# A change to a kernel

A Trainium2 kernel in Tile for eight cores. Each change is traced through the code before it is run; then its result is given, and at the end why.

## The inputs

From the reference program:

~~~python
D_MODEL = 2048
BATCH = 1
SEQ = 256
DEPTH = 1
N_ATTN_HEADS = 8
ATTN_HEAD_DIM = 128
ATTN_WIDTH = N_ATTN_HEADS * ATTN_HEAD_DIM
Q_BLOCK = 128
LRU_WIDTH = D_MODEL // 2
LRU_BLOCKS = 8
LRU_BLOCK = LRU_WIDTH // LRU_BLOCKS
CONV_WIDTH = 4
LRU_C = 8.0
D_FF = ((8 * D_MODEL // 3 + 255) // 256) * 256
N_MOD = 9
EPS = 1e-6
IN_WIDTHS = (ATTN_WIDTH, ATTN_WIDTH, ATTN_WIDTH, LRU_WIDTH, LRU_WIDTH, D_MODEL, D_MODEL)
IN_TOTAL = sum(IN_WIDTHS)
IN_SPLITS = tuple(int(s) for s in np.cumsum(IN_WIDTHS)[:-1])
kernel_name = "hybrid_stickbreak_rglru_macaron_adaln"
_drawn_inputs = setup_float32
def setup_float32(seed: int = 0) -> dict:
    key = jax.random.key(0)
    ks = jax.random.split(key, 24)
    f32 = jnp.float32
    def nrm(k, shape, std):
        return jax.random.normal(k, shape, f32) * std
    u = jax.random.uniform(ks[13], (DEPTH, LRU_WIDTH), f32, 0.9, 0.999)
    a0 = u ** (1.0 / LRU_C)
    lam = jnp.log(a0) - jnp.log1p(-a0)
    return {
        "x": nrm(ks[0], (BATCH, SEQ, D_MODEL), 1.0),
        "c": nrm(ks[1], (BATCH, D_MODEL), 1.0),
        "w_ada": nrm(ks[2], (DEPTH, D_MODEL, N_MOD * D_MODEL), 0.5 * D_MODEL ** -0.5),
        "b_ada": nrm(ks[3], (DEPTH, N_MOD * D_MODEL), 0.01),
        "norm_ffn1": 1.0 + nrm(ks[4], (DEPTH, D_MODEL), 0.01),
        "w_ffn1_in": nrm(ks[5], (DEPTH, D_MODEL, 2 * D_FF), D_MODEL ** -0.5),
        "w_ffn1_out": nrm(ks[6], (DEPTH, D_FF, D_MODEL), D_FF ** -0.5),
        "norm_mix": 1.0 + nrm(ks[7], (DEPTH, D_MODEL), 0.01),
        "w_in": nrm(ks[8], (DEPTH, D_MODEL, IN_TOTAL), D_MODEL ** -0.5),
        "conv_w": nrm(ks[9], (DEPTH, CONV_WIDTH, LRU_WIDTH), CONV_WIDTH ** -0.5),
        "conv_b": nrm(ks[10], (DEPTH, LRU_WIDTH), 0.01),
        "w_rg_gate": nrm(ks[11], (DEPTH, LRU_BLOCKS, LRU_BLOCK, LRU_BLOCK), LRU_BLOCK ** -0.5),
        "b_rg_gate": nrm(ks[12], (DEPTH, LRU_WIDTH), 0.01),
        "w_in_gate": nrm(ks[14], (DEPTH, LRU_BLOCKS, LRU_BLOCK, LRU_BLOCK), LRU_BLOCK ** -0.5),
        "b_in_gate": nrm(ks[15], (DEPTH, LRU_WIDTH), 0.01),
        "lru_lambda": lam,
        "w_branch_attn": nrm(ks[16], (DEPTH, ATTN_WIDTH, D_MODEL), ATTN_WIDTH ** -0.5),
        "w_branch_lru": nrm(ks[17], (DEPTH, LRU_WIDTH, D_MODEL), LRU_WIDTH ** -0.5),
        "w_out": nrm(ks[18], (DEPTH, D_MODEL, D_MODEL), D_MODEL ** -0.5),
        "norm_ffn2": 1.0 + nrm(ks[19], (DEPTH, D_MODEL), 0.01),
        "w_ffn2_in": nrm(ks[20], (DEPTH, D_MODEL, 2 * D_FF), D_MODEL ** -0.5),
        "w_ffn2_out": nrm(ks[21], (DEPTH, D_FF, D_MODEL), D_FF ** -0.5),
        "norm_final": 1.0 + nrm(ks[22], (D_MODEL,), 0.01),
    }
def setup_float32(seed=0):
    import zlib
    import numpy as np
    out = dict(_drawn_inputs(seed))
    spreads = {}
    factors = {'b_ada': 5.525,
     'norm_ffn1': 8.0,
     'norm_mix': 8.0,
     'conv_b': 8.0,
     'w_rg_gate': 2.8,
     'b_rg_gate': 64.0,
     'b_in_gate': 59.212,
     'norm_ffn2': 56.606,
     'norm_final': 31.828}
    for name, (base, spread) in spreads.items():
        noise = np.random.default_rng([zlib.crc32(name.encode()), seed]).standard_normal(out[name].shape)
        drawn = base * np.exp(spread * noise) if base else spread * noise
        out[name] = __import__('jax').numpy.asarray(drawn.astype(out[name].dtype))
    for name, factor in factors.items():
        out[name] = (out[name] * factor).astype(out[name].dtype)
    return out
def setup_inputs():
    return {k: jnp.asarray(v).astype(jnp.bfloat16) for k, v in setup_float32(0).items()}
~~~

## The kernel

This version passes the check below. Lines that stand in the diff are not repeated here, as marked.

~~~python
from concourse import mybir
import concourse.bass as bass
from concourse.masks import make_lower_triangular, make_upper_triangular
F32 = mybir.dt.float32
BF = mybir.dt.bfloat16
U16 = mybir.dt.uint16
ALU = mybir.AluOpType
ACT = mybir.ActivationFunctionType
ET = mybir.EngineType
D = 2048
NT = 256
DFF = 5632
FC = 704
# ... lines 14 to 20 stand in the diff
    nc = tc.nc
    V, S, T, G, SP = nc.vector, nc.scalar, nc.tensor, nc.gpsimd, nc.sync
    pid = SP.partition_id()
# ... lines 24 to 53 stand in the diff
        wp = es.enter_context(tc.tile_pool(name="wp", bufs=1))
        acc = es.enter_context(tc.tile_pool(name="acc", bufs=6, space=bass.MemoryType.PSUM))
        mis = es.enter_context(tc.tile_pool(name="mis", bufs=2, space=bass.MemoryType.PSUM))
        es.enter_context(tc.manual_schedule(engines={ET.PE, ET.SP, ET.Pool, ET.Activation, ET.DVE}))
        def sb(name, shape, dt=F32, tag=None, bufs=1):
            if tag is None:
                return pool.tile(shape, dt, name=name)
            return pool.tile(shape, dt, name=name, tag=tag, bufs=bufs)
        def w8(name, shape):
            return wp.tile(shape, BF, name=name, tag="w8", bufs=4)
        def wslot(name, shape, tag, dt=BF):
            return wp.tile(shape, dt, name=name, tag=tag, bufs={"finA": 4, "finB": 4, "fout": 6, "wa": 6}[tag])
        def pacc(name, shape=(128, 512), dt=F32):
            return acc.tile(list(shape), dt, name=name, tag="acc", bufs=6)
        def pmis(name, shape=(128, 512), dt=F32):
            return mis.tile(list(shape), dt, name=name, tag="mis", bufs=2)
        shg = [sb(f"shg{i}", [128, 8, 2], BF) for i in range(3)]
        ey = [sb(f"ey{t}", [128, 8, 272], BF) for t in range(2)]
        rv = [sb(f"rv{t}", [128, 8, 256], BF) for t in range(2)]
        ya, yl = rv
        em = [sb(f"em{t}", [128, 8, 256], BF) for t in range(2)]
        hx = [sb(f"hx{t}", [128, 8, 256], BF) for t in range(2)]
        hg = rv + em + hx
        stg = [sb(f"stg{i}", [128, 8, 2]) for i in range(3)]
        cc = es.enter_context(tc.collective(
            replica_groups=GROUP,
            shared_outs=[t[:] for t in shg + ey + hg + stg],
            sems=26,
        ))
        semi = iter(range(26))
        def xchg(dst, src, repeat=None, rearrange=None):
            s = cc.sems[next(semi)]
            if repeat:
                inc = cc.remote_dma_broadcast_einops(dst, src, remote_sem=s, repeat=repeat)
            else:
                inc = cc.remote_dma_broadcast_einops(dst, src, remote_sem=s, rearrange=rearrange)
            cc.wait_inc(s, inc, acquire=[dst])
        AG = "R p f -> S p R f"
        A2A = "R p S f -> S p R f"
        vcc = sb("vcc", [16, 128], BF)
        SP.dma_start(out=vcc[:], in_=ins["c"][0].rearrange("(k d) -> k d", d=128))
        vb = sb("vb", [20, 128], BF)
        S.dma_start(out=vb[0:18, :], in_=ins["b_ada"][0].rearrange("(m d) -> m d", d=D)[:, bass.ds(pida * 256, 256)].rearrange("m (t d) -> m t d", t=2))
        S.dma_start(out=vb[18:20, :], in_=ins["norm_ffn1"][0][bass.ds(pida * 256, 256)].rearrange("(t d) -> t d", t=2))
        vr = sb("vr", [14, 128], BF)
        def sload(out, in_):
            small.append(lambda: SP.dma_start(out=out, in_=in_))
        for i, n in enumerate(["norm_mix", "norm_ffn2"]):
            sload(vr[2 * i:2 * i + 2, :], ins[n][0][bass.ds(pid * 256, 256)].rearrange("(t d) -> t d", t=2))
        sload(vr[4:6, :], ins["norm_final"][bass.ds(pid * 256, 256)].rearrange("(t d) -> t d", t=2))
        sload(vr[6:10, :], ins["conv_w"][0][:, bass.ds(pid * 128, 128)])
# ... lines 105 to 154 stand in the diff
        G.affine_select(out=identf[:], in_=identf[:], compare_op=ALU.is_equal, fill=0.0, base=0, pattern=[[-1, 128]], channel_multiplier=1)
        ltri = sb("ltri", [128, 128])
        make_lower_triangular(nc, ltri[:], -1.0, diag=True)
        negm = sb("negm", [128, 128], BF)
        make_lower_triangular(nc, negm[:], -1e30, diag=True)
        mhalf = sb("mhalf", [128, 2])
        V.memset(mhalf[:], -0.5)
        nonesf = sb("nonesf", [128, 128])
        V.memset(nonesf[:], -1.0)
        onesf = sb("onesf", [128, 128])
        V.memset(onesf[:], 1.0)
        onesb = sb("onesb", [128, 128], BF)
        V.memset(onesb[:], 1.0)
        xrp = sb("xrp", [128, 259])
        V.memset(xrp[:, 0:3], 0.0)
        V.tensor_copy(ident[:], identf[:])
        warm = sb("warm", [128, 2])
        S.activation(warm[:], mhalf[:], ACT.Silu)
        pv = pmis("pv", [128, 36], BF)
        T.transpose(pv[:, 0:16], vcc[:], ident[0:16, 0:16])
        vT = sb("vT", [128, 64])
        cf = sb("cf", [128, 16])
        S.activation(cf[:], pv[:, 0:16], ACT.Silu)
        cact = sb("cact", [128, 16, 2], BF)
        V.tensor_copy(cact[:, :, 0], cf[:])
        V.tensor_sub(cact[:, :, 1], cf[:], cact[:, :, 0])
        def bada(m):
            return vT[:, 16 + 2 * m:18 + 2 * m]
        mods = sb("mods", [128, 18])
        def ada(m):
# ... lines 185 to 191 stand in the diff
        dg = sb("dg", [128, 2, 128])
        rstd = sb("rstd", [128, 256])
        def expand(cols, out, name):
            for u in range(2):
                V.tensor_scalar(out=dg[:, u, :], in0=identf[:], scalar1=cols[:, u:u + 1], scalar2=None, op0=ALU.mult)
            ps = pmis(name, (128, 256))
# ... lines 198 to 228 stand in the diff
        T.transpose(pv[:, 16:36], vb[:], ident[0:20, 0:20])
        V.tensor_copy(vT[:, 16:36], pv[:, 16:36])
        pxo = pmis("pxo", [128, 2, 256], BF)
        for t in range(2):
            for u in range(2):
                T.transpose(pxo[:, t, u * 128:(u + 1) * 128], xo[:, u, t * 128:(t + 1) * 128], ident[:])
        xTo = sb("xTo", [128, 2, 256], BF)
        S.copy(xTo[:], pxo[:])
        ada(1)
        a1 = sb("a1", [128, 2])
        V.scalar_tensor_tensor(out=a1[:], in0=mods[:, 2:4], scalar=1.0, in1=vT[:, 34:36], op0=ALU.add, op1=ALU.mult)
        pst = pacc("pstx", (128, 2))
        for t in range(2):
# ... lines 242 to 255 stand in the diff
            for p in range(0, n, 2):
                seq += [(i, a) for i in range(16 - tail, 16) for a in range(p, min(n, p + 2))]
            for i, a in seq:
                if mid and i == 13:
                    mid()
# ... lines 261 to 267 stand in the diff
            S.copy(b2[:, 2 * j + 1:2 * j + 2], psu[:, 256:257])
            ug = pool.tile([128, 256], F32, name=f"f2g{j}", tag="unsc", bufs=4)
            V.tensor_mul(ug[:], psg[:, 0:256], rstd[:])
            s = sil[j % 3]
            S.activation(s[:], ug[:], ACT.Silu, bias=b2[:, 2 * j:2 * j + 1])
# ... lines 273 to 286 stand in the diff
                    sent(j)
# ... lines 288 to 300 stand in the diff
            S.activation(sil[2][64:128, :], um[0:64, :], ACT.Silu, bias=b2[0:64, 10:11])
# ... lines 302 to 339 stand in the diff
        S.activation(spl[:, 0:1], vT[:, 63:64], ACT.Softplus, scale=-1.0)
        V.tensor_scalar(out=spl[:, 1:2], in0=spl[:, 0:1], scalar1=-4.0, scalar2=None, op0=ALU.mult)
        V.tensor_scalar(out=spl[:, 2:3], in0=spl[:, 0:1], scalar1=4.0, scalar2=None, op0=ALU.mult)
# ... lines 343 to 391 stand in the diff
            S.mul(bq[:, n:n + 1], pq[n][:, 256:257], sc)
            u = pool.tile([128, 256], F32, name=f"un{n}", tag="unsc", bufs=4)
            V.tensor_mul(u[:], pq[n][:, 0:256], rstd[:])
            return u
        def qkv_evac(n):
            sc = SCALE if n == 0 else 1.0
            u = unscale(n, sc)
            o = sb(f"qkv{n}", [128, 256], BF)
            S.activation(o[:], u[:], ACT.Identity, bias=bq[:, n:n + 1], scale=sc)
            return o
        tg = [sb(f"tg{n}", [128, 256], tag="tsig", bufs=4) for n in range(4)]
        def gate_evac(n):
            u = unscale(5 + n, 0.5)
# ... lines 405 to 413 stand in the diff
        u = unscale(3)
        S.activation(xrp[:, 3:259], u[:], ACT.Identity, bias=bq[:, 3:4])
        pz = pacc("pz", (128, 384))
        T.matmul(pz[:, 0:256], lhsT=kT[:, 0:128], rhs=qT[:], start=True, stop=False, skip_group_check=True)
        T.matmul(pz[:, 256:384], lhsT=kT[:, 128:256], rhs=qT[:, 128:256], start=False, stop=False, skip_group_check=True)
        T.matmul(pz[:, 0:128], lhsT=ident[:], rhs=negm[:], start=False, stop=False, skip_group_check=True)
        T.matmul(pz[:, 256:384], lhsT=ident[:], rhs=negm[:], start=False, stop=False, skip_group_check=True)
        spz = sb("spz", [128, 3, 128])
        S.activation(spz[:].rearrange("p a b -> p (a b)"), pz[:], ACT.Softplus)
        S.activation(warm[:], mhalf[:], ACT.Exp)
        xc = sb("xc", [128, 256])
        V.tensor_scalar(out=xc[:], in0=xrp[:, 0:256], scalar1=vT[:, 56:57], scalar2=vT[:, 60:61], op0=ALU.mult, op1=ALU.add)
        for j in range(1, 3):
            V.scalar_tensor_tensor(out=xc[:], in0=xrp[:, j:j + 256], scalar=vT[:, 56 + j:57 + j], in1=xc[:], op0=ALU.mult, op1=ALU.add)
        xcb = sb("xcb", [128, 256], BF)
        V.scalar_tensor_tensor(out=xcb[:], in0=xrp[:, 3:259], scalar=vT[:, 59:60], in1=xc[:], op0=ALU.mult, op1=ALU.add)
        mix_mm(4, (0, 1))
        ug = unscale(4)
        gx = sb("gx", [128, 256], tag="tlru", bufs=6)
        V.tensor_scalar(out=gx[:], in0=ug[:], scalar1=bq[:, 4:5], scalar2=None, op0=ALU.add)
        g2t = sb("g2t", [128, 256], tag="tlru", bufs=6)
        G.tensor_mul(g2t[:], gx[:], gx[:])
# ... lines 436 to 446 stand in the diff
        aa = sb("aa", [128, 256], tag="tlru", bufs=6)
# ... lines 448 to 453 stand in the diff
        wz = sb("wz", [128, 384], BF)
        S.activation(wz[:], pz[:], ACT.Exp)
        S.activation(g2t[:], g2t[:], ACT.Tanh, scale=0.7978845608028654)
        pvt = pmis("pvt", [128, 2, 128], BF)
        for b in range(2):
            T.transpose(pvt[:, b, :], vTt[:, b * 128:(b + 1) * 128], ident[:])
        vtok = sb("vtok", [128, 2, 128], BF)
        V.tensor_copy(vtok[:], pvt[:])
        V.scalar_tensor_tensor(out=xc[:], in0=gts[1][:], scalar=1.0, in1=xc[:], op0=ALU.add, op1=ALU.mult)
        t1 = sb("t1", [128, 256], tag="tlru", bufs=6)
        V.tensor_mul(t1[:], aa[:], aa[:])
        V.scalar_tensor_tensor(out=t1[:], in0=t1[:], scalar=1.0, in1=th[:], op0=ALU.add, op1=ALU.mult)
        S.activation(t1[:], t1[:], ACT.Sqrt)
        mix_mm(5, (0, 1))
        pya = pmis("pya", (128, 256))
        T.matmul(pya[:], lhsT=vtok[:, 0, :], rhs=wz[:, 0:256], start=True, stop=False, skip_group_check=True)
        T.matmul(pya[:, 128:256], lhsT=vtok[:, 1, :], rhs=wz[:, 256:384], start=False, stop=True, skip_group_check=True)
        yao = sb("yao", [128, 256], BF)
        V.tensor_copy(yao[:], pya[:])
        xchg(ya[:], yao[:], repeat=AG)
        S.activation(warm[:], mhalf[:], ACT.Silu)
        V.tensor_mul(xc[:], xc[:], t1[:])
        hl = sb("hl", [128, 256], tag="tlru", bufs=6)
# ... lines 477 to 484 stand in the diff
            gate_evac(n)
        mg = [sb(f"mg{t}", [128, 256], BF) for t in range(2)]
# ... lines 487 to 493 stand in the diff
        ada(5)
        g2h = sb("g2h", [128, 2])
# ... lines 496 to 534 stand in the diff
                ph = pmis("ph", (128, 2, 256))
                for u in range(2):
# ... lines 537 to 549 stand in the diff
                if u == 0 and k == 2:
# ... lines 551 to 557 stand in the diff
        ssf = sb("ssf", [128, 2, 2])
        for u in range(2):
            h3 = sb(f"h3{u}", [128, 256], tag="tsig", bufs=4)
            V.tensor_mul(h3[:], pso[u][:], g3b[:])
# ... lines 562 to 578 stand in the diff
~~~

## The check

Each version is built for the chip and then run in the instruction-level simulator with its race detector on. The run must end, and the outputs must be finite and agree with the reference within bounds. A version can fail by a data race, a semaphore race, a deadlock, NaN or inf, wrong values, a read of memory that it has not written, or a refusal by the build. The simulator fills memory that was never written with NaN and refuses most reads of bytes that still belong to an earlier tile. Tile gives a tile its slot at its first write; tiles of one tag take their slots in the order in which the code first writes them, while other ready work may be reordered; a deadlock over slots is found when the kernel is built. The race detector takes semaphore waits and drains, with what follows from them, as order. Queue order serves between TensorE's matmuls and transposes, except in the row-tile case below; on another engine it does not order a compute instruction's write after an earlier compute instruction's read, whatever the distance. It also counts as data races, when nothing orders them, two engines on one PSUM bank and 32-partition quadrant, reads included; two matmuls from different row tiles of one tiling mode into one bank and quadrant; and two Pool instructions in which different Q7 cores both read or both write the same 16 partitions, the cores being counted from each operand's start partition. A wait on an engine's compute instruction covers its earlier compute instructions. Most reads of SBUF or PSUM bytes last written under another tensor's name are refused, padding included.

## Change 1, to the kernel above

~~~diff
--- before.py
+++ after.py
@@ -14,7 +14,7 @@
 EPS = 1e-6
 GROUP = [list(range(8))]
 SCALE = 128 ** -0.5
-LIMIT = 1000000
+WINDOW = 2.7
 def input_shard_spec():
     return {}
 def kernel(tc, ins, outs):
@@ -24,30 +24,57 @@
     pida = S.partition_id()
     wdmas = []
     small = []
-    def wload(out, in_):
-        n = 2
-        for e in in_.shape:
-            n *= e
-        if n > 300000:
-            h = in_.shape[1] // 2
-            ix = (slice(None),) * (len(in_.shape) - 2)
-            wload(out[(slice(None), slice(0, h)) + ix], in_[(slice(None), slice(0, h)) + ix])
-            wload(out[(slice(None), slice(h, 2 * h)) + ix], in_[(slice(None), slice(h, 2 * h)) + ix])
-            return
+    tiles = {}
+    stream = []
+    state = {"hold": None}
+    def issue(out, in_, cost):
         d = SP.dma_start(out=out, in_=in_)
+        def after(dep, why):
+            tc.add_manual_dep(d.ins, dep.ins.name, mybir.DependencyInfo(mybir.DependencyClass.Sync, mybir.DependencyReason.DATA), reason=why)
         tot = 0
-        for dep, nb in reversed(wdmas):
-            tot += nb
-            if tot >= LIMIT:
-                tc.add_manual_dep(
-                    d.ins, dep.ins.name,
-                    mybir.DependencyInfo(mybir.DependencyClass.Sync, mybir.DependencyReason.DATA),
-                    reason="load window",
-                )
+        for dep, c in reversed(wdmas):
+            tot += c
+            if tot >= WINDOW:
+                after(dep, "load window")
                 break
-        wdmas.append((d, n))
+        if state["hold"] is not None:
+            after(state["hold"], "exchange first")
+            state["hold"] = None
+        wdmas.append((d, cost))
         if small and len(wdmas) % 2 == 0 and len(wdmas) > 12:
             small.pop(0)()
+    def wload(key, alloc, parts):
+        def pieces(out, in_):
+            n = 2
+            for e in in_.shape:
+                n *= e
+            if n > 300000:
+                h = in_.shape[1] // 2
+                ix = (slice(None),) * (len(in_.shape) - 2)
+                return pieces(out[(slice(None), slice(0, h)) + ix], in_[(slice(None), slice(0, h)) + ix]) + pieces(
+                    out[(slice(None), slice(h, 2 * h)) + ix], in_[(slice(None), slice(h, 2 * h)) + ix])
+            return [(out, in_, n / 330e3 * (2 if in_.shape[-1] < 256 else 1))]
+        def start():
+            tiles[key] = alloc()
+            ps = [p for o, i in parts(tiles[key]) for p in pieces(o, i)]
+            stream[0:1] = [(key, lambda p=p: issue(*p), p[2]) for p in ps]
+        stream.append((key, None, start))
+    def step():
+        if stream[0][1] is None:
+            stream[0][2]()
+        key, fn, c = stream.pop(0)
+        fn()
+        return c
+    def feed(us):
+        t = 0.0
+        while stream and t < us:
+            t += step()
+    def hold(ins):
+        state["hold"] = ins
+    def get(key):
+        while any(e[0] == key for e in stream):
+            step()
+        return tiles[key]
     from contextlib import ExitStack
     with ExitStack() as es:
         pool = es.enter_context(tc.tile_pool(name="sb", bufs=1))
@@ -105,50 +132,62 @@
         for i, n in enumerate(["conv_b", "b_rg_gate", "b_in_gate", "lru_lambda"]):
             sload(vr[10 + i:11 + i, :], ins[n][:, bass.ds(pid * 128, 128)])
         wada = ins["w_ada"][0].rearrange("(k p) c -> p k c", p=128)
-        adat = {}
         def load_ada(m):
-            ts = []
             for hf in range(2):
-                t = wslot(f"ada{m}{hf}", [128, 8, 256], "wa")
-                wload(t[:], wada[:, hf * 8:hf * 8 + 8, bass.ds(pid * 256 + m * D, 256)])
-                ts.append(t)
-            adat[m] = ts
+                wload(("ada", m, hf), lambda: wslot(f"ada{m}{hf}", [128, 8, 256], "wa"),
+                      lambda t, hf=hf: [(t[:], wada[:, hf * 8:hf * 8 + 8, bass.ds(pid * 256 + m * D, 256)])])
+        def load_in(which):
+            wi = ins[f"w_{which}_in"][0].rearrange("(k p) c -> p k c", p=128)
+            for i in range(4):
+                ks = slice(4 * i, 4 * i + 4)
+                wload((which, "a", i), lambda i=i: wslot(f"{which}a{i}", [128, 4, 768], "finA"),
+                      lambda t, ks=ks: [(t[:, h:h + 2, g * 384:(g + 1) * 384], wi[:, ks.start + h:ks.start + h + 2, bass.ds(pid * FC + g * DFF, 384)]) for h in (0, 2) for g in range(2)])
+            for i in range(4):
+                ks = slice(4 * i, 4 * i + 4)
+                wload((which, "b", i), lambda i=i: wslot(f"{which}b{i}", [128, 4, 640], "finB"),
+                      lambda t, ks=ks: [
+                          (t[:, :, 0:320], wi[:, ks, bass.ds(pid * FC + 384, 320)]),
+                          (t[:, :, 384:640], wi[:, ks, bass.ds(pid * FC + DFF + 384, 256)]),
+                          (t[:, :, 320:384], wi[:, ks, bass.ds(pid * FC + DFF + 640, 64)])])
+        def in_lhs(which, k, g, j):
+            t = get((which, "a" if j < 3 else "b", k // 4))
+            c0 = g * 384 + j * 128 if j < 3 else {(0, 3): 0, (0, 4): 128, (2, 5): 256, (1, 3): 384, (1, 4): 512}[(g, j)]
+            return t[:, k % 4, c0:c0 + 128]
         xsrc = ins["x"][0].rearrange("(u p) d -> p u d", p=128)
-        xo = sb("xo", [128, 2, 256], BF)
-        wload(xo[:], xsrc[:, :, bass.ds(pid * 256, 256)])
+        win = ins["w_in"][0].rearrange("(k p) c -> p k c", p=128)
+        wload("xo", lambda: sb("xo", [128, 2, 256], BF), lambda t: [(t[:], xsrc[:, :, bass.ds(pid * 256, 256)])])
         load_ada(1)
         load_ada(0)
-        def load_in(which):
-            wi = ins[f"w_{which}_in"][0].rearrange("(k p) c -> p k c", p=128)
-            fa, fb = [], []
-            for i in range(4):
-                t = wslot(f"{which}a{i}", [128, 4, 768], "finA")
-                for g in range(2):
-                    wload(t[:, :, g * 384:(g + 1) * 384], wi[:, 4 * i:4 * i + 4, bass.ds(pid * FC + g * DFF, 384)])
-                fa.append(t)
-            for i in range(4):
-                t = wslot(f"{which}b{i}", [128, 4, 640], "finB")
-                ks = slice(4 * i, 4 * i + 4)
-                wload(t[:, :, 0:320], wi[:, ks, bass.ds(pid * FC + 384, 320)])
-                wload(t[:, :, 384:640], wi[:, ks, bass.ds(pid * FC + DFF + 384, 256)])
-                wload(t[:, :, 320:384], wi[:, ks, bass.ds(pid * FC + DFF + 640, 64)])
-                fb.append(t)
-            return fa, fb
-        def load_out(which):
-            wo = ins[f"w_{which}_out"][0]
-            fo = []
-            for i in range(6):
-                t = wslot(f"{which}o{i}", [128, D], "fout")
-                if i < 5:
-                    wload(t[:], wo[bass.ds(pid * FC + i * 128, 128), :])
-                else:
-                    wload(t[64:128, :], wo[bass.ds(pid * FC + 640, 64), :])
-                fo.append(t)
-            return fo
-        def in_lhs(fa, fb, k, g, j):
-            t = (fa if j < 3 else fb)[k // 4]
-            c0 = g * 384 + j * 128 if j < 3 else {(0, 3): 0, (0, 4): 128, (2, 5): 256, (1, 3): 384, (1, 4): 512}[(g, j)]
-            return t[:, k % 4, c0:c0 + 128]
+        load_in("ffn1")
+        wo1 = ins["w_ffn1_out"][0]
+        for i in range(6):
+            wload(("ffn1", "o", i), lambda i=i: wslot(f"ffn1o{i}", [128, D], "fout"),
+                  lambda t, i=i: [(t[:], wo1[bass.ds(pid * FC + i * 128, 128), :])] if i < 5 else [(t[64:128, :], wo1[bass.ds(pid * FC + 640, 64), :])])
+        for m in (2, 4, 3):
+            load_ada(m)
+        for n in (0, 1, 3, "r", "i", 2, 4):
+            if n in ("r", "i"):
+                g = ins["w_rg_gate" if n == "r" else "w_in_gate"]
+                wload(("wgt", n), lambda n=n: sb(f"wgt{n}", [128, 128], BF), lambda t, g=g: [(t[:], g[0, bass.ds(pid, 1), :, :].rearrange("o c d -> c (o d)"))])
+            else:
+                wload(("wq", n), lambda n=n: wslot(f"wq{n}", [128, 16, 128], "finA" if n in (0, 1, 3) else "finB"),
+                      lambda t, n=n: [(t[:], win[:, :, bass.ds(pid * 128 + n * 1024, 128)])])
+        for i in range(2):
+            wload(("wg", i), lambda i=i: w8(f"wg{i}", [128, 16, 256]), lambda t, i=i: [(t[:], win[:, :, bass.ds(pid * 256 + 5120 + i * D, 256)])])
+        wload("wb", lambda: w8("wb", [128, 2, 8, 256]),
+              lambda t: [(t[:, i, :, :], ins[n][0].rearrange("(k p) c -> p k c", p=128)[:, :, bass.ds(pid * 256, 256)]) for i, n in enumerate(["w_branch_attn", "w_branch_lru"])])
+        wload("wo", lambda: w8("wo", [128, 16, 256]), lambda t: [(t[:], ins["w_out"][0].rearrange("(k p) c -> p k c", p=128)[:, :, bass.ds(pid * 256, 256)])])
+        for m in (5, 7, 6):
+            load_ada(m)
+        load_in("ffn2")
+        load_ada(8)
+        wo2 = ins["w_ffn2_out"][0].rearrange("(r h) d -> h r d", r=8)
+        for j in range(6):
+            p0 = 64 if j == 5 else 0
+            wload(("ffn2", "o", j), lambda j=j: wslot(f"ffn2o{j}", [128, 8, 256], "fout"),
+                  lambda t, j=j, p0=p0: [(t[p0:128, :, :], wo2[j * 128:j * 128 + 128 - p0, :, bass.ds(pid * 256, 256)])])
+        xo = get("xo")
+        feed(6.9)
         ident = sb("ident", [128, 128], BF)
         identf = sb("identf", [128, 128])
         G.memset(identf[:], 1.0)
@@ -185,7 +224,7 @@
             ps = pmis(f"pada{m}", [128, 2, 2])
             for t in range(2):
                 for k in range(16):
-                    T.matmul(ps[:, t, :], lhsT=adat[m][k // 8][:, k % 8, t * 128:(t + 1) * 128], rhs=cact[:, k, :], start=(k == 0), stop=(k == 15))
+                    T.matmul(ps[:, t, :], lhsT=get(("ada", m, k // 8))[:, k % 8, t * 128:(t + 1) * 128], rhs=cact[:, k, :], start=(k == 0), stop=(k == 15))
             V.tensor_add(mods[:, 2 * m:2 * m + 2], ps[:, :, 0], bada(m))
             V.tensor_add(mods[:, 2 * m:2 * m + 2], ps[:, :, 1], mods[:, 2 * m:2 * m + 2])
         sv = sb("sv", [128, 2])
@@ -198,31 +237,46 @@
             T.matmul(ps[:], lhsT=onesf[:], rhs=dg[:].rearrange("p a b -> p (a b)"), start=True, stop=True)
             S.copy(out, ps[:])
         def expand_rstd(name):
-            V.tensor_scalar(out=sv[:], in0=sv[:], scalar1=1.0 / D, scalar2=EPS, op0=ALU.mult, op1=ALU.add)
-            G.tensor_tensor(out=sv[:], in0=sv[:], in1=mhalf[:], op=ALU.pow)
+            G.tensor_scalar(out=sv[:], in0=sv[:], scalar1=EPS, scalar2=-0.5, op0=ALU.add, op1=ALU.pow)
             expand(sv, rstd[:], name)
         zs = [sb(f"zs{t}", [128, 256], BF) for t in range(2)]
         sq = [sb(f"sq{t}", [128, 256], BF) for t in range(2)]
-        def finish_h(h, t, ps, gate, base, a, pst):
+        def finish_h(h, t, ps, gate, base, pm, pst):
+            ga, ba = pm
+            z = V.scalar_tensor_tensor(out=zs[t][:], in0=ps, scalar=ga[:, t:t + 1], in1=ba[:, t, :], op0=ALU.mult, op1=ALU.add)
+            xchg(ey[t][:, :, 0:256], zs[t][:], repeat=AG)
             V.scalar_tensor_tensor(out=h[:, t, :], in0=ps, scalar=gate[:, t:t + 1], in1=base[:, t, :], op0=ALU.mult, op1=ALU.add)
-            send_z(h[:, t, :], t, a, pst)
+            stat(h[:, t, :], t, pst)
+            return z
+        def premul(gate, base, a):
+            ga = sb(f"ga{len(pre)}", [128, 2])
+            V.tensor_mul(ga[:], gate[:], a[:])
+            ba = sb(f"ba{len(pre)}", [128, 2, 256], tag="ba", bufs=1)
+            for t in range(2):
+                V.tensor_scalar(out=ba[:, t, :], in0=base[:, t, :], scalar1=a[:, t:t + 1], scalar2=None, op0=ALU.mult)
+            pre.append((ga, ba))
+            return ga, ba
+        pre = []
         def send_z(h, t, a, pst):
             V.tensor_scalar(out=zs[t][:], in0=h, scalar1=a[:, t:t + 1], scalar2=None, op0=ALU.mult)
             xchg(ey[t][:, :, 0:256], zs[t][:], repeat=AG)
+            stat(h, t, pst)
+        def stat(h, t, pst):
             S.activation(sq[t][:], h, ACT.Square)
             for u in range(2):
                 T.matmul(pst[:, u:u + 1], lhsT=sq[t][:, u * 128:(u + 1) * 128], rhs=onesb[:, 0:1], start=(t == 0 and u == 0), stop=(t == 1), skip_group_check=True)
         def send_stat(pst, i):
             s = sb(f"sts{i}", [128, 2])
-            V.tensor_copy(s[:], pst[:])
+            V.tensor_scalar(out=s[:], in0=pst[:], scalar1=1.0 / D, scalar2=None, op0=ALU.mult)
             xchg(stg[i][:], s[:], repeat=AG)
         def make_rstd(i):
             V.tensor_reduce(out=sv[:], in_=stg[i][:].rearrange("p r u -> p u r"), axis=mybir.AxisListType.X, op=ALU.add)
             expand_rstd(f"prs{i}")
         def send_shift(i, m):
             s = sb(f"shs{i}", [128, 2], BF)
-            V.tensor_copy(s[:], mods[:, 2 * m:2 * m + 2])
+            d = V.tensor_copy(s[:], mods[:, 2 * m:2 * m + 2])
             xchg(shg[i][:], s[:], repeat=AG)
+            return d
         def put_shift(i):
             for t in range(2):
                 V.tensor_copy(ey[t][:, :, 256:257], shg[i][:, :, t:t + 1])
@@ -242,14 +296,14 @@
             send_z(xTo[:, t, :], t, a1, pst)
         send_stat(pst, 0)
         ada(0)
-        send_shift(0, 0)
+        hold(send_shift(0, 0))
         put_shift(0)
         G1 = [(0, 0), (1, 0), (0, 1), (1, 1), (0, 2), (1, 2)]
         G2 = [(0, 3), (1, 3), (0, 4), (1, 4), (2, 5)]
         b2 = sb("b2", [128, 16])
         hid = [sb(f"hid{j}", [128, 256], BF) for j in range(6)]
         sil = [sb(f"sil{j}", [128, 256]) for j in range(3)]
-        def in_group(fa, fb, tiles, order, mid=None, tail=0):
+        def in_group(which, tiles, order, mid=None, tail=0):
             pss = [pacc(f"p2{g}{j}", (128, 257)) for g, j in tiles]
             n = len(tiles)
             seq = [(i, a) for i in range(16 - tail) for a in range(n)]
@@ -261,7 +315,7 @@
                     mid = None
                 t, r = order[i]
                 g, j = tiles[a]
-                T.matmul(pss[a][:], lhsT=in_lhs(fa, fb, 2 * r + t, g, j), rhs=ey[t][:, r, 0:257], start=(i == 0), stop=(i == 15), skip_group_check=True)
+                T.matmul(pss[a][:], lhsT=in_lhs(which, 2 * r + t, g, j), rhs=ey[t][:, r, 0:257], start=(i == 0), stop=(i == 15), skip_group_check=True)
             return pss
         def evac2(psg, psu, j):
             S.copy(b2[:, 2 * j:2 * j + 1], psg[:, 256:257])
@@ -273,14 +327,16 @@
             uu = pool.tile([128, 256], F32, name=f"f2u{j}", tag="unsc", bufs=4)
             V.tensor_mul(uu[:], psu[:, 0:256], rstd[:])
             V.scalar_tensor_tensor(out=hid[j][:], in0=uu[:], scalar=b2[:, 2 * j + 1:2 * j + 2], in1=s[:], op0=ALU.add, op1=ALU.mult)
+        gfb = sb("gfb", [128, 256])
         def small_cols():
             pv2 = pmis("pv2", [128, 14], BF)
             T.transpose(pv2[:], vr[:], ident[0:14, 0:14])
             V.tensor_copy(vT[:, 50:64], pv2[:])
+            expand(vT[:, 54:56], gfb[:], "pgf")
         TR = [(t, r) for t in range(2) for r in range(8)]
         RT = [(t, r) for r in range(8) for t in range(2)]
-        def ffn_in(fa, fb, mid, order=TR, between=None, sent=None, after=None):
-            pss = in_group(fa, fb, [(0, 0), (1, 0), (0, 1), (1, 1), (0, 2), (1, 2)], order, mid, tail=4)
+        def ffn_in(which, mid, order=TR, between=None, sent=None, after=None):
+            pss = in_group(which, [(0, 0), (1, 0), (0, 1), (1, 1), (0, 2), (1, 2)], order, mid, tail=4)
             for j in range(3):
                 evac2(pss[2 * j], pss[2 * j + 1], j)
                 if sent:
@@ -288,13 +344,13 @@
             if between:
                 between()
             for j in (3, 4):
-                pss = in_group(fa, fb, [(0, j), (1, j)], order)
+                pss = in_group(which, [(0, j), (1, j)], order)
                 evac2(pss[0], pss[1], j)
                 if sent:
                     sent(j)
                 if after:
                     after(j)
-            (pm,) = in_group(fa, fb, [(2, 5)], order)
+            (pm,) = in_group(which, [(2, 5)], order)
             S.copy(b2[:, 10:11], pm[:, 256:257])
             um = pool.tile([128, 256], F32, name="f2m", tag="unsc", bufs=4)
             V.tensor_mul(um[:], pm[:, 0:256], rstd[:])
@@ -302,38 +358,7 @@
             V.scalar_tensor_tensor(out=hid[5][64:128, :], in0=um[64:128, :], scalar=b2[64:128, 10:11], in1=sil[2][64:128, :], op0=ALU.add, op1=ALU.mult)
             if sent:
                 sent(5)
-        fa1, fb1 = load_in("ffn1")
-        fout1 = load_out("ffn1")
-        load_ada(2)
-        load_ada(4)
-        load_ada(3)
-        win = ins["w_in"][0].rearrange("(k p) c -> p k c", p=128)
-        wq = []
-        for n in range(5):
-            t = wslot(f"wq{n}", [128, 16, 128], "finA" if n < 3 else "finB")
-            wload(t[:], win[:, :, bass.ds(pid * 128 + n * 1024, 128)])
-            wq.append(t)
-        wgt = []
-        for i, n in enumerate(["w_rg_gate", "w_in_gate"]):
-            t = sb(f"wgt{i}", [128, 128], BF)
-            wload(t[:], ins[n][0, bass.ds(pid, 1), :, :].rearrange("o c d -> c (o d)"))
-            wgt.append(t)
-        wg = []
-        for i in range(2):
-            t = w8(f"wg{i}", [128, 16, 256])
-            for hf in range(2):
-                wload(t[:, hf * 8:hf * 8 + 8, :], win[:, hf * 8:hf * 8 + 8, bass.ds(pid * 256 + 5120 + i * D, 256)])
-            wg.append(t)
-        wb = w8("wb", [128, 2, 8, 256])
-        for i, n in enumerate(["w_branch_attn", "w_branch_lru"]):
-            wload(wb[:, i, :, :], ins[n][0].rearrange("(k p) c -> p k c", p=128)[:, :, bass.ds(pid * 256, 256)])
-        wo = w8("wo", [128, 16, 256])
-        for hf in range(2):
-            wload(wo[:, hf * 8:hf * 8 + 8, :], ins["w_out"][0].rearrange("(k p) c -> p k c", p=128)[:, hf * 8:hf * 8 + 8, bass.ds(pid * 256, 256)])
-        load_ada(5)
-        load_ada(7)
-        load_ada(6)
-        ffn_in(fa1, fb1, lambda: make_rstd(0), order=RT, between=small_cols)
+        ffn_in("ffn1", lambda: make_rstd(0), order=RT, between=small_cols)
         hb = sb("hb", [128, 2])
         spl = sb("spl", [128, 3])
         V.tensor_scalar(out=hb[:], in0=vT[:, 61:63], scalar1=0.5, scalar2=None, op0=ALU.mult)
@@ -343,49 +368,60 @@
         part = em
         def out_dims(t):
             pss = {}
-            seq = [(q, j2, k) for k in range(6) for q in range(4) for j2 in range(2)] if t == 0 else [(q, j2, k) for q in range(4) for j2 in range(2) for k in range(6)]
+            seq = [(q, j2, k) for k in range(4) for q in range(4) for j2 in range(2)] + [(q, j2, k) for q in range(4) for k in (4, 5) for j2 in range(2)] if t == 0 else [(q, j2, k) for q in range(4) for j2 in range(2) for k in range(6)]
             for q, j2, k in seq:
                 if q not in pss:
                     pss[q] = pacc(f"po{t}{q}")
                 c0 = (2 * (2 * q + j2) + t) * 128
                 p0 = 64 if k == 5 else 0
-                T.matmul(pss[q][:, j2 * 256:(j2 + 1) * 256], lhsT=fout1[k][p0:128, c0:c0 + 128], rhs=hid[k][p0:128, :], start=(k == 0 and j2 == 0), stop=(k == 5), skip_group_check=True)
+                T.matmul(pss[q][:, j2 * 256:(j2 + 1) * 256], lhsT=get(("ffn1", "o", k))[p0:128, c0:c0 + 128], rhs=hid[k][p0:128, :], start=(k == 0 and j2 == 0), stop=(k == 5), skip_group_check=True)
             for q in range(4):
                 if q % 2 == 0:
                     S.copy(part[t][:, 2 * q:2 * q + 2, :], pss[q][:])
                 else:
-                    V.tensor_copy(part[t][:, 2 * q:2 * q + 2, :], pss[q][:])
+                    d = V.tensor_copy(part[t][:, 2 * q:2 * q + 2, :], pss[q][:])
             xchg(rv[t][:], part[t][:], rearrange=A2A)
+            return d
         def rs_sum(t, name):
             ps = pmis(name, (128, 256))
             for r in range(8):
                 T.matmul(ps[:], lhsT=ident[:], rhs=rv[t][:, r, :], start=(r == 0), stop=(r == 7))
             return ps
-        out_dims(0)
+        d0 = out_dims(0)
         ada(2)
-        out_dims(1)
         ada(4)
+        hold(d0)
+        feed(0.1)
         g1h = sb("g1h", [128, 2])
         V.tensor_scalar(out=g1h[:], in0=mods[:, 4:6], scalar1=0.5, scalar2=None, op0=ALU.mult)
         a2 = sb("a2", [128, 2])
         V.scalar_tensor_tensor(out=a2[:], in0=mods[:, 8:10], scalar=1.0, in1=vT[:, 50:52], op0=ALU.add, op1=ALU.mult)
+        pm1 = premul(g1h, xTo, a2)
+        d1 = out_dims(1)
+        ada(3)
+        send_shift(1, 3)
+        put_shift(1)
+        feed(2.0)
+        hold(d1)
+        feed(0.1)
         h1 = sb("h1", [128, 2, 256])
         pst = pacc("pst0", (128, 2))
         ps = rs_sum(0, "rs0")
-        finish_h(h1, 0, ps[:], g1h, xTo, a2, pst)
-        ada(3)
-        send_shift(1, 3)
+        z0 = finish_h(h1, 0, ps[:], g1h, xTo, pm1, pst)
+        hold(z0)
         ps = rs_sum(1, "rs1")
-        finish_h(h1, 1, ps[:], g1h, xTo, a2, pst)
+        z1 = finish_h(h1, 1, ps[:], g1h, xTo, pm1, pst)
+        feed(1.5)
+        hold(z1)
+        feed(0.1)
         send_stat(pst, 1)
-        put_shift(1)
         pq = {}
         def mix_mm(n, ts):
             if n not in pq:
                 pq[n] = pacc(f"pq{n}", (128, 257))
             for t in ts:
                 for r in range(8):
-                    w = wq[n][:, 2 * r + t, :] if n < 5 else wg[(n - 5) // 2][:, 2 * r + t, ((n - 5) % 2) * 128:((n - 5) % 2) * 128 + 128]
+                    w = get(("wq", n))[:, 2 * r + t, :] if n < 5 else get(("wg", (n - 5) // 2))[:, 2 * r + t, ((n - 5) % 2) * 128:((n - 5) % 2) * 128 + 128]
                     T.matmul(pq[n][:], lhsT=w, rhs=ey[t][:, r, 0:257], start=(t == 0 and r == 0), stop=(t == 1 and r == 7), skip_group_check=True)
         bq = sb("bq", [128, 16])
         def unscale(n, sc=1.0):
@@ -405,9 +441,10 @@
             S.activation(tg[n][:], u[:], ACT.Tanh, bias=bq[:, 5 + n:6 + n], scale=0.5)
         for n in (0, 1, 3):
             mix_mm(n, (0,))
-        for n in (0, 1, 3):
+        for n in (0, 1):
             mix_mm(n, (1,))
         make_rstd(1)
+        mix_mm(3, (1,))
         mix_mm(2, (0, 1))
         qT = qkv_evac(0)
         kT = qkv_evac(1)
@@ -436,11 +473,10 @@
         G.tensor_scalar(out=g2t[:], in0=g2t[:], scalar1=0.044715, scalar2=1.0, op0=ALU.mult, op1=ALU.add)
         G.tensor_mul(g2t[:], g2t[:], gx[:])
         V.scalar_tensor_tensor(out=xc[:], in0=xrp[:, 3:259], scalar=vT[:, 59:60], in1=xc[:], op0=ALU.mult, op1=ALU.add)
-        vTt = qkv_evac(2)
         gts = []
         for i in range(2):
             ps = pmis(f"plg{i}", (128, 256))
-            T.matmul(ps[:], lhsT=wgt[i][:], rhs=xcb[:], start=True, stop=True)
+            T.matmul(ps[:], lhsT=get(("wgt", "ri"[i]))[:], rhs=xcb[:], start=True, stop=True)
             o = sb(f"lg{i}", [128, 256], tag="tlru", bufs=6)
             S.activation(o[:], ps[:], ACT.Tanh, bias=hb[:, i:i + 1], scale=0.5)
             gts.append(o)
@@ -448,6 +484,7 @@
         S.activation(aa[:], gts[0][:], ACT.Exp, scale=spl[:, 1:2], bias=spl[:, 1:2])
         th = sb("th", [128, 256], tag="tlru", bufs=6)
         S.activation(th[:], gts[0][:], ACT.Tanh, scale=spl[:, 2:3], bias=spl[:, 2:3])
+        vTt = qkv_evac(2)
         T.matmul(pz[:, 0:256], lhsT=ltri[:], rhs=spz[:, 0:2, :], start=False, stop=False, skip_group_check=True)
         T.matmul(pz[:, 128:256], lhsT=nonesf[:], rhs=spz[:, 2, :], start=False, stop=True, skip_group_check=True)
         T.matmul(pz[:, 256:384], lhsT=ltri[:], rhs=spz[:, 2, :], start=False, stop=True, skip_group_check=True)
@@ -477,8 +514,11 @@
         V.tensor_tensor_scan(out=hl[:], data0=aa[:], data1=xc[:], initial=0.0, op0=ALU.mult, op1=ALU.add)
         V.scalar_tensor_tensor(out=gx[:], in0=g2t[:], scalar=1.0, in1=gx[:], op0=ALU.add, op1=ALU.mult)
         ylo = sb("ylo", [128, 256], BF)
-        V.scalar_tensor_tensor(out=ylo[:], in0=hl[:], scalar=0.25, in1=gx[:], op0=ALU.mult, op1=ALU.mult)
+        dy = V.scalar_tensor_tensor(out=ylo[:], in0=hl[:], scalar=0.25, in1=gx[:], op0=ALU.mult, op1=ALU.mult)
         xchg(yl[:], ylo[:], repeat=AG)
+        feed(0.1)
+        hold(dy)
+        feed(0.1)
         gate_evac(0)
         for n in (1, 2, 3):
             mix_mm(5 + n, (0, 1))
@@ -487,7 +527,7 @@
         def branch(i, t, src):
             ps = pacc(f"pb{i}{t}", (128, 256))
             for r in range(8):
-                T.matmul(ps[:], lhsT=wb[:, i, r, t * 128:(t + 1) * 128], rhs=src[:, r, :], start=(r == 0), stop=(r == 7))
+                T.matmul(ps[:], lhsT=get("wb")[:, i, r, t * 128:(t + 1) * 128], rhs=src[:, r, :], start=(r == 0), stop=(r == 7))
             V.scalar_tensor_tensor(out=tg[2 * i + t][:], in0=tg[2 * i + t][:], scalar=1.0, in1=ps[:], op0=ALU.add, op1=ALU.mult)
         for t in range(2):
             branch(0, t, ya)
@@ -496,39 +536,32 @@
         V.tensor_scalar(out=g2h[:], in0=mods[:, 10:12], scalar1=0.5, scalar2=None, op0=ALU.mult)
         for t in range(2):
             branch(1, t, yl)
-            V.tensor_add(mg[t][:], tg[t][:], tg[2 + t][:])
+            dm = V.tensor_add(mg[t][:], tg[t][:], tg[2 + t][:])
             xchg(em[t][:], mg[t][:], repeat=AG)
         ada(7)
         a3 = sb("a3", [128, 2])
         V.scalar_tensor_tensor(out=a3[:], in0=mods[:, 14:16], scalar=1.0, in1=vT[:, 52:54], op0=ALU.add, op1=ALU.mult)
+        pm2 = premul(g2h, h1, a3)
+        ada(6)
+        send_shift(2, 6)
+        put_shift(2)
+        feed(0.1)
+        hold(dm)
+        feed(3.0)
+        wo = get("wo")
         pw = [pacc(f"pw{t}", (128, 256)) for t in range(2)]
-        for t in range(2):
-            for r in range(8):
-                for n in range(2):
-                    T.matmul(pw[n][:], lhsT=wo[:, 2 * r + t, n * 128:(n + 1) * 128], rhs=em[t][:, r, 0:256], start=(t == 0 and r == 0), stop=(t == 1 and r == 7), skip_group_check=True)
+        for t, r, n in [(0, r, n) for r in range(8) for n in range(2)] + [(1, r, n) for n in range(2) for r in range(8)]:
+            T.matmul(pw[n][:], lhsT=wo[:, 2 * r + t, n * 128:(n + 1) * 128], rhs=em[t][:, r, 0:256], start=(t == 0 and r == 0), stop=(t == 1 and r == 7), skip_group_check=True)
         h2 = sb("h2", [128, 2, 256])
         pst = pmis("pst1", (128, 2))
         for t in range(2):
-            finish_h(h2, t, pw[t][:], g2h, h1, a3, pst)
+            dz = finish_h(h2, t, pw[t][:], g2h, h1, pm2, pst)
+        hold(dz)
         send_stat(pst, 2)
-        ada(6)
-        send_shift(2, 6)
-        put_shift(2)
-        fa2, fb2 = load_in("ffn2")
         def send_hid(j):
             p0 = 64 if j == 5 else 0
             xchg(hg[j][p0:128, :, :], hid[j][p0:128, :], repeat=AG)
-        load_ada(8)
-        fo2 = []
-        for j in range(6):
-            t = wslot(f"ffn2o{j}", [128, 8, 256], "fout")
-            p0 = 64 if j == 5 else 0
-            wsrc = ins["w_ffn2_out"][0].rearrange("(r h) d -> h r d", r=8)
-            n = 128 - p0
-            wload(t[p0:128, :, :], wsrc[j * 128:j * 128 + n, :, bass.ds(pid * 256, 256)])
-            fo2.append(t)
         g3b = sb("g3b", [128, 256], tag="tlru", bufs=6)
-        gfb = sb("gfb", [128, 256], tag="tlru", bufs=6)
         h2k = sb("h2k", [128, 2, 256])
         def tail_prep(j):
             if j == 3:
@@ -537,13 +570,12 @@
                     for t in range(2):
                         T.transpose(ph[:, u, t * 128:(t + 1) * 128], h2[:, t, u * 128:(u + 1) * 128], identf[:])
                 S.copy(h2k[:], ph[:])
-                expand(vT[:, 54:56], gfb[:], "pgf")
             elif j == 4:
                 ada(8)
                 V.tensor_scalar(out=mods[:, 16:18], in0=mods[:, 16:18], scalar1=0.5, scalar2=None, op0=ALU.mult)
         def tail_g3():
             expand(mods[:, 16:18], g3b[:], "pg3")
-        ffn_in(fa2, fb2, lambda: make_rstd(2), sent=send_hid, after=tail_prep)
+        ffn_in("ffn2", lambda: make_rstd(2), sent=send_hid, after=tail_prep)
         def out_tok(u):
             ps = pacc(f"pt{u}", (128, 256))
             for k in range(6):
@@ -551,7 +583,7 @@
                     tail_g3()
                 p0 = 64 if k == 5 else 0
                 for r in range(8):
-                    T.matmul(ps[:], lhsT=hg[k][p0:128, r, u * 128:(u + 1) * 128], rhs=fo2[k][p0:128, r, :], start=(k == 0 and r == 0), stop=(k == 5 and r == 7))
+                    T.matmul(ps[:], lhsT=hg[k][p0:128, r, u * 128:(u + 1) * 128], rhs=get(("ffn2", "o", k))[p0:128, r, :], start=(k == 0 and r == 0), stop=(k == 5 and r == 7))
             return ps
         pso = [out_tok(u) for u in range(2)]
         res = [w8(f"res{u}", [128, D]) for u in range(2)]
@@ -562,17 +594,16 @@
             V.tensor_add(h3[:], h3[:], h2k[:, u, :])
             fo = sb(f"fo{u}", [128, 264], BF)
             j3 = sb(f"j3{u}", [128, 256], tag="tsig", bufs=4)
-            S.activation(j3[:], h3[:], ACT.Square, accum_out=fo[:, 256:258].bitcast(F32))
+            S.activation(j3[:], h3[:], ACT.Square, scale=D ** -0.5, accum_out=fo[:, 256:258].bitcast(F32))
             V.tensor_mul(fo[:, 0:256], h3[:], gfb[:])
             xchg(ey[u][:, :, 0:258].bitcast(U16), fo[:, 0:258].bitcast(U16), repeat=AG)
             V.reduce_sum(ssf[:, u, 0:1], ey[u][:, :, 256:258].bitcast(F32).rearrange("p r o -> p (r o)"), axis=mybir.AxisListType.X)
-            V.tensor_scalar(out=ssf[:, u, 1:2], in0=ssf[:, u, 0:1], scalar1=1.0 / D, scalar2=EPS, op0=ALU.mult, op1=ALU.add)
-            G.tensor_tensor(out=ssf[:, u, 1:2], in0=ssf[:, u, 1:2], in1=mhalf[:, 0:1], op=ALU.pow)
-            for hf in range(2):
-                o = res[u][:, hf * 1024:(hf + 1) * 1024].rearrange("p (r d) -> p r d", r=4)
-                src = ey[u][:, hf * 4:hf * 4 + 4, 0:256]
-                if hf == 0:
-                    V.tensor_scalar(out=o, in0=src, scalar1=ssf[:, u, 1:2], scalar2=None, op0=ALU.mult)
+            G.tensor_scalar(out=ssf[:, u, 1:2], in0=ssf[:, u, 0:1], scalar1=EPS, scalar2=-0.5, op0=ALU.add, op1=ALU.pow)
+            for eng, r0, r1 in ((V, 0, 3), (S, 6, 8), (V, 3, 6)):
+                o = res[u][:, r0 * 256:r1 * 256].rearrange("p (r d) -> p r d", r=r1 - r0)
+                if eng is V:
+                    V.tensor_scalar(out=o, in0=ey[u][:, r0:r1, 0:256], scalar1=ssf[:, u, 1:2], scalar2=None, op0=ALU.mult)
                 else:
-                    S.mul(o, src, ssf[:, u, 1:2])
-                SP.dma_start(out=outs[0][0, u * 128:(u + 1) * 128, hf * 1024:(hf + 1) * 1024], in_=res[u][:, hf * 1024:(hf + 1) * 1024])
+                    S.mul(o, ey[u][:, r0:r1, 0:256], ssf[:, u, 1:2])
+            for c0, c1 in ((0, 768), (768, 2048)):
+                SP.dma_start(out=outs[0][0, u * 128:(u + 1) * 128, c0:c1], in_=res[u][:, c0:c1])
~~~

### Trace

1. The diff, hunk by hunk.
   - Header: `LIMIT` becomes `WINDOW = 2.7`.
   - Loader: `wload` now only appends to `stream`. `issue`, `step`, `feed` and `get` emit the DMAs later on SP. `small.pop(0)()` stays inside the issue routine.
   - Load list: all weights are queued in one order (xo, ada 1 and 0, ffn1 a/b/o, ada 2/4/3, wq/wgt, wg, wb, wo, ada 5/7/6, ffn2, ada 8, ffn2 o), followed by `get("xo")` and `feed(6.9)`. Tags are wa, finA, finB, fout and w8; wq 3 goes to finA.
   - `ada`: reads through `get`.
   - Norm and statistics: `expand_rstd` becomes one Pool op, and 1/D moves into `send_stat`. `finish_h` uses `premul` columns; new tiles are ga0, ga1 and ba (tag ba, bufs 1).
   - ffn_in: reads through `get`. `gfb` moves to its own tile and is filled in `small_cols`.
   - Old block of up-front loads before the first `ffn_in`: removed.
   - `out_dims`, `ada(3)`, `ada(6)` and the mix section: reordered, with holds.
   - Tail: output split 3/2/3 over V, S, V; Square is scaled; two stores per u.

2. Stream mechanics. `start` replaces entry 0 with its pieces: `stream[0:1] = [(key, lambda p=p: issue(*p), p[2]) for p in ps]`. Each piece binds its own `p`. `get(key)` steps while any entry carries the key, so it emits everything ahead of that key and nothing behind it. In `load_ada`, the alloc lambda `lambda: wslot(f"ada{m}{hf}", ...)` does not bind `hf`, so both halves are named with hf = 1. They are still two separate `wslot` calls, stored under distinct keys with the source bound by `hf=hf`. The contents are right, and only the label repeats. The passing code also repeats a label over two tiles, with `f2g{j}` in both ffn calls.

3. Emission is now lazy, so every non-stream load tied to it needs a count. The small loads are emitted only by `if small and len(wdmas) % 2 == 0 and len(wdmas) > 12: small.pop(0)()`. The entries in `small` are norm_mix, norm_ffn2, norm_final, conv_w, conv_b, b_rg_gate, b_in_gate and lru_lambda, 8 in all. They fill vr rows 0:2, 2:4, 4:6, 6:10, 10, 11, 12 and 13. Pops happen at counts 14, 16, 18, 20, 22, 24, 26 and 28, so all eight need 28 weight DMAs. Question: how many weight DMAs have been emitted when vr is read?

4. Pieces before the read.
   - xo: 2·128·2·256 = 131072 bytes, 1 piece.
   - Each ada half: 2·128·8·256 = 524288, above 300000, so 2 pieces of 262144. Two m values with two halves each give 8. Running total 9.
   - Each ffn1 a tile has four parts, `for h in (0, 2) for g in range(2)`, of 2·128·2·384 = 196608 bytes, one piece each. Four tiles give 16. Running total 25.
   - The b tiles follow, starting at piece 26.

5. Which of these have been stepped? `get("xo")` emits 1. `feed(6.9)` adds ada pieces of 262144/330e3 = 0.794; eight sum to 6.355, below 6.9, so one a-piece of 0.596 is also emitted, giving 6.951 and a stop. That is 10 DMAs. `ada(1)` and `ada(0)` find their keys already drained and step nothing. `hold(send_shift(0, 0))` only sets a state variable.

6. `ffn_in("ffn1", ..., order=RT, between=small_cols)` runs group one with j = 0, 1, 2. `get((which, "a" if j < 3 else "b", k // 4))` asks only for a tiles.
   - First trip, k = 0: a0 is drained, count 9 + 4 = 13.
   - Middle, k = 8: a2, count 21.
   - Last, k = 15: a3, count 25.
   The `mid` callback `make_rstd(0)` steps nothing. After three `evac2` calls comes `between()`, before any b tile is requested. The count is still 25.

7. At 25, pops have happened at 14, 16, 18, 20, 22 and 24: six. The two left are `sload(vr[10 + i:11 + i, :], ...)` for i = 2 and 3, so rows 12 and 13 (b_in_gate, lru_lambda) have no write yet in the program. `small_cols` then does `T.transpose(pv2[:], vr[:], ident[0:14, 0:14])`, which reads all 14 rows. Could another writer cover them? vr is made by `vr = sb("vr", [14, 128], BF)` with no memset, and only `sload` writes it. Tile can only order a read after writes already traced; the two missing DMAs come later, at counts 26 and 28, inside the b-tile steps, and become writes after this read. The read therefore takes bytes never written.

8. Consequence. `V.tensor_copy(vT[:, 50:64], pv2[:])` carries those rows to vT columns 62 and 63, used by `hb` (61:63) and `spl` (63:64), the RG-LRU gates. vT is not reloaded afterwards, so the late DMAs do not help. The removed block explains the change: formerly `load_in("ffn1")`, the out weights and later loads were all traced before this `ffn_in`, so the count was far past 28.

9. The other new read in `small_cols`, `expand(vT[:, 54:56], gfb[:], "pgf")`, uses vr rows 4:6, popped third at count 18. It comes after the copy of vT, so it is fed.

10. Pool operands: `G.tensor_scalar(out=sv[:], in0=sv[:], scalar1=EPS, scalar2=-0.5, op0=ALU.add, op1=ALU.pow)` has SBUF input and output only, so the Trainium skill's ban on PSUM for GpSimd is met. Pow was already used on this engine. 1/D moves to `send_stat`, so sv holds the mean before EPS: the same value as before.

11. `finish_h` computes ps·(gate·a) + base·a, equal to (ps·gate + base)·a. It has one PSUM tensor input, `ps`; ba is SBUF. VectorE's limit of one PSUM tensor input is respected. ba1 is written after the last ba0 read, both on V, and Tile tracks the tag's release.

12. Holds add waits from an SP load on a DVE instruction already traced (`send_shift`, `d0`, `z0`, `dy`, `dm`), so these edges point backwards in the program. No cycle shows from them. The finA order is four ffn1 tiles, then wq 0, 1, 3, then ffn2.

13. Tail: column ranges 0:768, 1536:2048 and 768:1536 cover r 0..8 exactly. Stores 0:768 and 768:2048 follow all three writers, so that closes.

14. Weighing. The certain fault on any schedule is the transpose of vr with rows 12 and 13 unwritten: 25 weight DMAs emitted where 28 are needed. It precedes the mix and all outputs. NaN would follow from the same bytes. The forecast is a refusal or failure at that read.

Verdict before the run: it reads memory that it has not written, or goes out of bounds (chance of passing: 4 in 100).

### Result

The version was refused by the build.

~~~text
AssertionError: tensor_scalar on nc.gpsimd: op0=add and op1=pow must each be one of bypass, add, subtract, mult, max, min, is_equal, is_gt, is_ge, is_le, is_lt, the Pool engine's TENSOR_SCALAR op set (neuron-cc: NCC_IXCG966 "Instruction engine check failed (Pool)"; a bit-vector op pair is a Vector-engine-only form there, NCC_IBIR766). not_equal and the bit-vector ops run on nc.vector.tensor_scalar; divide, pow, mod and abs_max on neither engine's tensor_scalar
~~~

## Trying a fix

The build refuses a `tensor_scalar` on `nc.gpsimd` with op0=add and op1=pow: its list for the Pool engine has add but not pow, and it allows pow on neither engine's `tensor_scalar`. Two lines of the change have that form, one in `expand_rstd` and one on `ssf` in the tail. Both fuse the EPS addition with the power, which used to be a `G.tensor_tensor` against `mhalf`. Step 10 passed the form because pow ran there before, but in another instruction. A repair can add EPS separately and restore that tensor_tensor. 1/D can stay where the change moved it. Steps 4 to 7 also hold: 25 weight loads pop six of the eight small loads before `small_cols` reads all of `vr`. Rows 12 and 13 need their loads traced first. Emptying `small` there does not depend on a load count.

~~~diff
--- before.py
+++ after.py
@@ -238,5 +238,6 @@
             S.copy(out, ps[:])
         def expand_rstd(name):
-            G.tensor_scalar(out=sv[:], in0=sv[:], scalar1=EPS, scalar2=-0.5, op0=ALU.add, op1=ALU.pow)
+            V.tensor_scalar(out=sv[:], in0=sv[:], scalar1=EPS, scalar2=None, op0=ALU.add)
+            G.tensor_tensor(out=sv[:], in0=sv[:], in1=mhalf[:], op=ALU.pow)
             expand(sv, rstd[:], name)
         zs = [sb(f"zs{t}", [128, 256], BF) for t in range(2)]
@@ -330,4 +331,6 @@
         gfb = sb("gfb", [128, 256])
         def small_cols():
+            while small:
+                small.pop(0)()
             pv2 = pmis("pv2", [128, 14], BF)
             T.transpose(pv2[:], vr[:], ident[0:14, 0:14])
@@ -599,5 +602,6 @@
             xchg(ey[u][:, :, 0:258].bitcast(U16), fo[:, 0:258].bitcast(U16), repeat=AG)
             V.reduce_sum(ssf[:, u, 0:1], ey[u][:, :, 256:258].bitcast(F32).rearrange("p r o -> p (r o)"), axis=mybir.AxisListType.X)
-            G.tensor_scalar(out=ssf[:, u, 1:2], in0=ssf[:, u, 0:1], scalar1=EPS, scalar2=-0.5, op0=ALU.add, op1=ALU.pow)
+            V.tensor_scalar(out=ssf[:, u, 1:2], in0=ssf[:, u, 0:1], scalar1=EPS, scalar2=None, op0=ALU.add)
+            G.tensor_tensor(out=ssf[:, u, 1:2], in0=ssf[:, u, 1:2], in1=mhalf[:, 0:1], op=ALU.pow)
             for eng, r0, r1 in ((V, 0, 3), (S, 6, 8), (V, 3, 6)):
                 o = res[u][:, r0 * 256:r1 * 256].rearrange("p (r d) -> p r d", r=r1 - r0)
~~~

Both powers take the tensor_tensor form of the passing version, and the mean already carries 1/D. The two late loads are traced before the transpose, so it waits for all 14 rows of `vr`. No tile is added. The order of slots in wa, finA, finB, fout and w8 recounts without a cycle. What remains is a fault that the refusal hid, in the holds, the space for the separate `gfb` and `ba`, or the exchanges. Chance of passing: 80 in 100.

The patched version passed the check.

The run confirms that the build accepts the separate power at both sites and that the results hold within the check's bounds; the patched version was not run on a chip. It cures the refusal. No run tested the `small` hunk alone, so the missing `vr` rows rest on the count. Given up are the fused Pool instruction, at the cost of one Vector instruction per site, and the spacing of the last two small loads.

## Why change 1 failed

Pow is legal on the Pool engine or not by instruction: the build's rule for `tensor_scalar` admits a fixed op set there, and being able to take a power in `tensor_tensor` does not extend it. Before the change, a Vector `tensor_scalar` with mult and add applied 1/D and EPS, and the Pool `tensor_tensor` took the exponent from `mhalf`, so no `tensor_scalar` carried pow.

The second point is the trace's own and was not run alone: Tile orders a read only after writes traced before it.

On a chip. The build refuses this version, so no program exists and nothing reaches a chip.

The trace in hindsight. Step 10 went wrong. It cleared `op0=ALU.add, op1=ALU.pow` because "Pow was already used on this engine". The diff shows the removed `tensor_tensor` beside the new `tensor_scalar`, which should have raised the question; the allowed set itself appears only in the message. The rest of step 10, on PSUM and on the mean before EPS, holds.

Steps 3 to 8 named another fault, two `vr` rows unwritten at `small_cols`. The count holds on recounting (1 + 8 + 16 weight DMAs, six pops), but the build stopped before it could show, and the patched version mends both at once, so no run shows that fault by itself. Step 14 forecast the failure at that read, which is false: the build refused the instruction in `make_rstd(0)`, and the simulator, where such a read could show, runs only after the build.

To carry over. When a change fuses steps into another instruction, check each ALU op against that instruction's own op set on its engine; the same op in `tensor_tensor` does not show that `tensor_scalar` takes it.
